# A change to a kernel

A Trainium2 kernel in raw Bass. Each change is traced through the code before it is run; then its result is given, and at the end why.

## The inputs

From the reference program:

~~~python
D_MODEL = 1024
BATCH = 1
SEQ = 512
DEPTH = 2
DEC_BATCH = 8
DEC_SEQ = 4
PAST_LEN = 2048
PAGE_SIZE = 128
HEAD_DIM = 64
EPS = 1e-6
ROPE_THETA = 10000.0
NEG_INF = -1e30
BIG = 1e9
FOX_HEADS = 8
FOX_WIDTH = FOX_HEADS * HEAD_DIM
FOX_QBLOCK = 128
FOX_GATE_BIAS = 4.0
POOL_WINDOWS = (2, 4, 8, 16)
POOL_GROUPS = len(POOL_WINDOWS)
POOL_WIDTH = D_MODEL - FOX_WIDTH
POOL_GROUP_CH = POOL_WIDTH // POOL_GROUPS
POOL_BUF = max(POOL_WINDOWS) - 1
AB_IN = 3 * FOX_WIDTH + FOX_HEADS + POOL_WIDTH
NSA_HEADS = D_MODEL // HEAD_DIM
NSA_KV_HEADS = 4
NSA_KV_WIDTH = NSA_KV_HEADS * HEAD_DIM
NSA_BRANCHES = 3
NSA_IN = NSA_HEADS * HEAD_DIM + 6 * NSA_KV_WIDTH + NSA_BRANCHES * NSA_HEADS
CMP_BLOCK = 32
CMP_STRIDE = 16
CMP_HIDDEN = 256
SEL_BLOCK = 64
SEL_TOPK = 16
WINDOW = 512
NSA_QBLOCK = 32
D_FF = ((8 * D_MODEL + 3 * 256 - 1) // (3 * 256)) * 256
N_AB = (DEPTH + 1) // 2
N_NSA = DEPTH // 2
kernel_name = 'fox_pool_nsa_adaln_decoder_step'
~~~

The reference program's inputs, by name, type and shape:

~~~text
x_prompt: float32 [1, 512, 1024]
x_sample: float32 [8, 4, 1024]
cache_fox_k: float32 [1, 160, 128, 8, 64]
cache_fox_v: float32 [1, 160, 128, 8, 64]
cache_fox_logf: float32 [1, 160, 128, 8]
state_pool: float32 [1, 8, 15, 512]
cache_nsa_kc: float32 [1, 160, 128, 4, 64]
cache_nsa_vc: float32 [1, 160, 128, 4, 64]
cache_nsa_ks: float32 [1, 160, 128, 4, 64]
cache_nsa_vs: float32 [1, 160, 128, 4, 64]
state_nsa_kw: float32 [1, 8, 512, 4, 64]
state_nsa_vw: float32 [1, 8, 512, 4, 64]
page_table: int32 [8, 16]
c_prompt: float32 [1, 1024]
c_sample: float32 [8, 1024]
w_mod: float32 [2, 1024, 6144]
b_mod: float32 [2, 6144]
norm_mix: float32 [2, 1024]
norm_ffn: float32 [2, 1024]
w_up: float32 [2, 1024, 5632]
w_down: float32 [2, 2816, 1024]
ab_w_in: float32 [1, 1024, 2056]
ab_b_fgate: float32 [1, 8]
ab_q_norm: float32 [1, 64]
ab_k_norm: float32 [1, 64]
ab_pool_map: float32 [1, 4, 128, 128]
ab_pool_scale: float32 [1, 512]
ab_w_out: float32 [1, 1024, 1024]
nsa_w_in: float32 [1, 1024, 2608]
nsa_b_gate: float32 [1, 48]
nsa_q_norm: float32 [1, 64]
nsa_k_norm: float32 [1, 3, 64]
nsa_cmp_pos_k: float32 [1, 32, 64]
nsa_cmp_w1_k: float32 [1, 2048, 256]
nsa_cmp_w2_k: float32 [1, 256, 64]
nsa_cmp_pos_v: float32 [1, 32, 64]
nsa_cmp_w1_v: float32 [1, 2048, 256]
nsa_cmp_w2_v: float32 [1, 256, 64]
nsa_w_out: float32 [1, 1024, 1024]
~~~

## The kernel

This version passes the check below. Parts that the changes do not touch are left out, as marked.

~~~python
from contextlib import ExitStack, contextmanager
import numpy as np
import concourse.bass as bass
from concourse import mybir
F32 = mybir.dt.float32
I32 = mybir.dt.int32
U32 = mybir.dt.uint32
F32R = mybir.dt.float32r
ALU = mybir.AluOpType
ACT = mybir.ActivationFunctionType
AX = mybir.AxisListType
ds = bass.ds
P = 128
D = 1024
KD = D // P
TP = 512
NB = 8
TS = 4
NS = NB * TS
NT = TP + NS
HALF = NT // 2
PT_TILES = TP // P
# ... lines 23 to 29 left out
FH = 8
DFF = 2816
KF = DFF // P
NSA_BR = 3
# ... lines 34 to 37 left out
NCMP_P = TP // STRIDE - 1
# ... lines 39 to 49 left out
def take(engine, semaphore, value=1):
# ... lines 51 to 54 left out
        self.engine, self.semaphore = engine, semaphore
# ... lines 56 to 59 left out
class Kernel:
# ... lines 61 to 65 left out
    def stage(self):
# ... lines 67 to 69 left out
        with ExitStack() as held:
# ... lines 71 to 73 left out
            def sem(name):
                made.append(held.enter_context(nc.semaphore(f"{name}_{number}")))
                return made[-1]
# ... lines 77 to 89 left out
    def setup(self, early_sem):
        nc, i = self.nc, self.i
        self.ps = self.top.enter_context(nc.psum_tensor("ps", [P, 8, 512], F32))
        ps = self.ps
# ... lines 94 to 98 left out
        self.ident, self.bd, self.rot, self.after, self.dmask = (part(P) for _ in range(5))
        self.cos, self.sin = part(NT), part(NT)
        self.spent = self.CN[:, off[0] - 2 * NT:off[0]]
# ... lines 102 to 110 left out
        self.X = self.keep("X", [P, KD, NT])
        self.H = self.keep("H", [P, KD, NT])
# ... lines 113 to 115 left out
        self.pages = self.keep("pages", [1, NB * PAST // PAGE], I32)
        self.n_pages = i["cache_fox_k"].shape[0]
# ... lines 118 to 124 stand in the diff
            XR = sb("XR", [P, 5, D])
# ... lines 126 to 132 stand in the diff
            with nc.Block() as block:
                @block.sync
                def _(sp):
# ... lines 136 to 150 left out
                    for n in range(KD):
                        self.mod_load(sp, work, n)
                    sp.dma_start(self.first_in[0], i["ab_w_in"][0:4 * P, 0:256].rearrange("(k p) n -> p k n", p=P)).then_inc(self.first_in[1], 16)
                    for n in range(6):
                        self.mod_load(sp, self.early, n)
# ... lines 156 to 158 left out
                @block.scalar
                def _(act):
# ... lines 161 to 170 stand in the diff
                    pe.wait_ge(vec_in, 16 * n_vec)
                    nc.tensor.transpose(ps[:, 0, 0:P], R1[:, :], self.ident)
                    for k in range(KD):
                        last = nc.tensor.transpose(ps[:, 1, k * NS:(k + 1) * NS], XR[0:NS, 4, k * P:(k + 1) * P], self.ident[0:NS, 0:NS])
# ... lines 175 to 201 stand in the diff
                    link(nc.vector.tensor_copy(CT[:, :], ps[:, 0, P:P + 82]))
                    link(nc.vector.tensor_copy(self.CV[:, :, 0:9], CT[:, 0:72].rearrange("p (v k) -> p k v", k=KD)))
# ... lines 204 to 208 left out
                    link(nc.vector.tensor_copy(PF[:, 0, :], PG[:, :]))
                    link(nc.vector.tensor_scalar(PF[:, 0, :], PF[:, 0, :], float(CPP), self.pmod, ALU.mult, ALU.add))
# ... lines 211 to 220 stand in the diff
                held.enter_context(self.nc.sbuf_tensor(name + "_pad", [P, pad // 4], F32))
            return held.enter_context(self.nc.sbuf_tensor(name, shape, F32))
    def mod_work(self, name, sem, MR, W, rounds, banks):
        d = dict(rounds=rounds, banks=banks, slots=W.shape[1], W=W, MR=MR)
        d["full"] = [sem(f"{name}_full{n}") for n in range(d["slots"])]
        return d | {x: sem(f"{name}_{x}") for x in ("used", "rows", "turned", "added")}
    def mod_load(self, engine, d, n):
        (l, r), k, s = d["rounds"][n // KD], n % KD, n % d["slots"]
        if n >= d["slots"]:
            engine.wait_ge(d["used"], n - d["slots"] + 1)
        engine.dma_start(d["W"][:, s, :], self.i["w_mod"][l, k * P:(k + 1) * P, r * 2048:(r + 1) * 2048]).then_inc(d["full"][s], 16)
    def mod_bite(self, pe, d, n):
        i, k, s = n // KD, n % KD, n % d["slots"]
        pe.wait_ge(d["full"][s], 16 * (n // d["slots"] + 1))
        for a in range(4):
            last = self.nc.tensor.matmul(self.ps[32 * a:32 * a + 32, d["banks"][i][0], :], self.CV[:, k, :],
                                         d["W"][:, s, a * 512:(a + 1) * 512], start=(k == 0), stop=(k == KD - 1), skip_group_check=True)
        last.then_inc(d["used"], 1)
    def mod_rows(self, act, d, i):
        act.wait_ge(d["used"], KD * (i + 1))
        if i:
            act.wait_ge(d["turned"], i)
        self.nc.scalar.copy(d["MR"], self.ps[:, d["banks"][i][0], :]).then_inc(d["rows"], 1)
    def mod_turn(self, pe, d, i):
        pe.wait_ge(d["rows"], i + 1)
        for j in range(4):
            last = self.nc.tensor.transpose(self.ps[:, d["banks"][i][1], j * P:(j + 1) * P], d["MR"][:, j * P:(j + 1) * P], self.ident)
        last.then_inc(d["turned"], 1)
    def mod_add(self, dve, d, i):
        l, r = d["rounds"][i]
        dve.wait_ge(d["turned"], i + 1)
        turns = self.ps[:, d["banks"][i][1], :].rearrange("p (j a v) -> p a j v", j=4, a=4)[:, :, :, 0:9]
        bias = self.VT[:, l * 48 + r * 16:l * 48 + (r + 1) * 16].rearrange("p (a j) -> p a j", a=4)
        self.nc.vector.tensor_tensor(self.mod[:, l, r * 16:(r + 1) * 16, :].rearrange("p (a j) v -> p a j v", a=4), turns,
                                     bias.unsqueeze(3).to_broadcast([P, 4, 4, 9]), ALU.add).then_inc(d["added"], 1)
    NORM_SEMS = ("ms", "v", "ln", "r", "decode", "h", "x_high", "x_cut", "kept")
    def norm_tiles(self, sb, sem, l, which, spare, root=None):
        mod = self.mod
        if root is None:
            S, V, R = spare + [sb(x, [P, NT])[:, :] for x in ("S", "V", "R")[len(spare):]]
        else:
            S, V, R = None, None, root
# ... lines 263 to 267 left out
    SQUARES, SUM = 6, 7
    def square(self, act, n, k):
        if k >= 2:
            act.wait_ge(n["added"], k - 1)
        self.nc.scalar.activation(self.H[:, self.SQUARES if k else self.SUM, :], self.X[:, k, :], ACT.Square).then_inc(n["sq"], 1)
    def add_square(self, dve, link, n, k):
        dve.wait_ge(n["sq"], k + 1)
        link(self.nc.vector.tensor_tensor(self.H[:, self.SUM, :], self.H[:, self.SUM, :], self.H[:, self.SQUARES, :], ALU.add))
        dve.sem_inc(n["added"], 1)
    def root_act(self, act, n):
        nc, s = self.nc, n["sem"]
# ... lines 279 to 285 left out
        last.then_inc(n["sem"]["ms"], 1)
    def root_dve(self, dve, link, n, meanwhile):
        s, V = n["sem"], n["V"]
        dve.wait_ge(s["ms"], 1)
        link(self.nc.vector.tensor_scalar(V.rearrange("p (h n) -> p h n", h=2), self.ps[:, 0:2, 0:HALF], 1.0 / D, EPS, ALU.mult, ALU.add))
        dve.sem_inc(s["v"], 1)
        meanwhile()
        dve.wait_ge(s["r"], 1)
        newton(self.nc, link, n["R"], V, n["S"])
    def norm_act(self, act, n, XH, keep, meal=None):
        nc, H, s = self.nc, self.H, n["sem"]
# ... lines 297 to 299 left out
        nc.scalar.copy(XH[:, :, TP:NT], H[:, :, TP:NT]).then_inc(s["x_high"], 1)
        for k in range(KD):
            act.wait_ge(s["h"], k + 1)
            nc.scalar.activation(XH[:, k, 0:TP], H[:, k, 0:TP], ACT.Identity, bias=n["sh"][:, k, 0:1]).then_inc(s["x_high"], 1)
            if meal and k == 1 and meal[3] == KD:
                self.mod_rows(act, meal[0], meal[3] // KD - 1)
        for k in range(KD if keep else 0):
            act.wait_ge(s["x_cut"], k + 2)
            nc.scalar.activation(H[:, k, 0:TP], H[:, k, 0:TP], ACT.Identity, bias=n["sh"][:, k, 0:1]).then_inc(s["kept"], 1)
    def norm_pe(self, pe, n, meal=None):
# ... lines 310 to 318 left out
    def norm_dve(self, dve, link, n, XH, XL, cut_first, meal=None):
        nc, ps, X, H, s = self.nc, self.ps, self.X, self.H, n["sem"]
# ... lines 321 to 337 left out
        for k in range(KD):
            nc.vector.scalar_tensor_tensor(H[:, k, 0:TP], X[:, k, 0:TP], A[:, k, 0:1], R[:, 0:TP], ALU.mult, ALU.mult).then_inc(s["h"], 1)
            if k == 0:
                dve.wait_ge(s["x_high"], 1)
                nc.vector.tensor_tensor(XL[:, :, TP:NT], H[:, :, TP:NT], XH[:, :, TP:NT].bitcast(F32), ALU.subtract).then_inc(s["x_cut"], 1)
# ... lines 343 to 355 left out
    def linear(self, name, w, K, blocks, x=None, out=None, residual=None, norm=None, first=None, meal=None, more=None, beside=None, squares=False, root=None):
        nc, ps = self.nc, self.ps
# ... lines 358 to 360 left out
        with self.stage() as (sb, sem):
# ... lines 362 to 365 left out
            n_ = self.norm_tiles(sb, sem, *norm, [out[:, 2 * blocks - x, :] for x in (1, 2, 3)], root) if norm else None
# ... lines 367 to 369 left out
            used = [sem(f"w_used{s}") for s in range(2)]
# ... lines 371 to 376 left out
            sums = {x: sem("x_" + x) for x in ("new", "sq", "added")} if squares else None
            with nc.Block() as block:
# ... lines 379 to 406 left out
                def _(pe):
                    def x_there(k):
                        if norm:
                            pe.wait_ge(n_["sem"]["x_cut"], k + 2)
# ... lines 411 to 414 left out
                    for part in range(2):
                        for k in range(KL):
# ... lines 417 to 422 left out
                            for m in range(2):
# ... lines 424 to 429 left out
                                elif k == KL - 1 and m == 1:
                                    last.then_inc(used[0], 1)
# ... lines 432 to 435 left out
                    for j in range(1, blocks):
                        for part in range(2):
                            take(pe, cut[part])
                            for m in range(2):
# ... lines 440 to 448 left out
                                elif m == 1:
                                    last.then_inc(used[0], 1)
# ... lines 451 to 453 left out
                def _(act):
# ... lines 455 to 460 left out
                    for j in range(blocks):
                        for m in range(2 if residual is None else 0):
                            take(act, done[m])
                            if m == 1:
                                act.sem_inc(used[1], 1)
                            nc.scalar.copy(out[:, 2 * j + m, :].rearrange("p (h n) -> p h n", h=2),
                                           ps[:, 2 * m:2 * m + 2, 0:HALF]).then_inc(pfree[m], 1)
                        for m in range(2 if squares else 0):
                            act.wait_ge(sums["new"], 2 * j + m + 1)
# ... lines 470 to 473 left out
                def _(dve):
# ... lines 475 to 494 left out
                    def add_block(c):
                        X, l, g = self.X, *residual
                        for m in range(2):
                            take(dve, done[m])
                            if m == 1:
                                dve.sem_inc(used[1], 1)
# ... lines 501 to 536 left out
    def swiglu(self, l, meal=None, more=None):
        nc, ps, H = self.nc, self.ps, self.H
        up = self.i["w_up"][l].rearrange("(k p) (u n) -> p k u n", p=P, u=2)
        down = self.i["w_down"][l]
        with self.stage() as (sb_a, sem_a):
# ... lines 542 to 544 left out
            with self.stage() as (sb, sem):
# ... lines 546 to 556 left out
                used = [sem(f"pair_used{s}") for s in range(2)]
# ... lines 558 to 587 left out
                            pe.wait_ge(n_["sem"]["x_cut"], k + 2)
# ... lines 589 to 650 left out
    def finish(self):
        nc, ps, X = self.nc, self.ps, self.X
        with self.stage() as (sb, sem):
            Y = sb("Y", [P, 5, D])
            tr, ev, st = sem("tr"), sem("ev"), sem("y_stored")
# ... lines 656 to 686 left out
class Forget:
    def __init__(self, kernel, PT, NC, EP):
        self.k, self.PT, self.NC, self.EP = kernel, PT, NC, EP
        self.sums = PT[:, 9, :]
# ... lines 691 to 693 left out
        self.norm = norm["sem"]
        self.WF, self.WP, self.FB = sb("WF", [P, KD, FH]), sb("WP", [P, KD, 32]), sb("FB", [FH, 1])
        self.LT, self.TOT, self.SAME = sb("LT", [P, 5, FH]), sb("TOT", [P, NB]), sb("SAMEf", [P, 32])
        self.w_in, self.w_made, self.pre, self.copied, self.reduced, self.x, self.soft, self.lf, self.tr, self.ev, self.st, self.tot, self.cr, self.ac = (
            sem("fg_" + n) for n in ("w_in", "w_made", "pre", "copied", "reduced", "x", "soft", "lf", "tr", "ev", "st", "tot", "cross", "act"))
# ... lines 699 to 702 left out
    def store(self, sp):
# ... lines 704 to 713 left out
        nc, ps, k_ = self.k.nc, self.k.ps, self.k
# ... lines 715 to 737 left out
        nc, ps = self.k.nc, self.k.ps
# ... lines 739 to 747 left out
    def vector(self, dve, link, j):
        nc, ps, k = self.k.nc, self.k.ps, self.k
# ... lines 750 to 779 left out
        if j == 6:
            dve.wait_ge(self.tr, 1)
# ... lines 782 to 788 left out
class Gates:
# ... lines 790 to 792 left out
    def tiles(self, sb, sem, norm):
        self.norm = norm["sem"]
        self.WG, self.BG, self.G, self.DG = sb("WG", [P, KD, self.M]), sb("BG", [self.M, 1]), sb("G", [self.M, NT]), sb("DGt", [self.M, self.M, NS])
        self.w_in, self.nb, self.pre, self.ex, self.g, self.tr, self.mm = (sem("bg_" + n) for n in ("w_in", "nb", "pre", "ex", "g", "tr", "mm"))
# ... lines 797 to 799 left out
    def store(self, sp):
# ... lines 801 to 803 left out
    def tensor(self, pe, j):
        nc, ps, M = self.k.nc, self.k.ps, self.M
# ... lines 806 to 813 left out
        if j == 4:
# ... lines 815 to 817 left out
            last.then_inc(self.tr, 1)
# ... lines 819 to 829 left out
    def vector(self, dve, link, j):
        nc, ps, M, G = self.k.nc, self.k.ps, self.M, self.G
# ... lines 832 to 834 left out
        if j == 3:
# ... lines 836 to 839 left out
            nc.vector.tensor_tensor(self.DG[:, :, :], self.k.ident[0:M, 0:M].unsqueeze(2).to_broadcast([M, M, NS]),
                                    G[:, TP:NT].unsqueeze(1).to_broadcast([M, M, NS]), ALU.mult).then_inc(self.g, 1)
        if j == 5:
            dve.wait_ge(self.tr, 1)
# ... lines 844 to 848 left out
class Mixers(Kernel):
    def head_norm(self, PT, tiles, rope, loads=None, meal=None):
        nc, ps, CT = self.nc, self.ps, self.CT
        N = len(tiles)
        J = (N + 3) // 4
# ... lines 854 to 856 left out
        with self.stage() as (sb, sem):
            SQ = sb("SQ", [P, RING, NT])
            V, R, T = sb("V", [P, NT]), sb("R", [P, NT]), sb("T", [P, NT])
            SUM, SPREAD, SAME = sb("SUM", [P, J, 32]), sb("SPREAD", [P, J, P]), sb("SAMEh", [P, 32])
            if rope:
                ROT, TA, TB = sb("ROT", [P, len(gains), P]), sb("TA", [P, 3, NT]), sb("TB", [P, 2, NT])
            made, sq, summed, v, ln, r, root, turned, b_done, rows, spread, scaled, added, dc = (sem("hn_" + n) for n in (
# ... lines 864 to 868 left out
            with nc.Block() as block:
# ... lines 870 to 874 left out
                def _(act):
                    for t, (c, _) in enumerate(tiles):
                        if t >= RING:
                            act.wait_ge(summed, t // RING)
                        nc.scalar.activation(SQ[:, t % RING, :], PT[:, c, :], ACT.Square).then_inc(sq, 1)
# ... lines 880 to 886 left out
                def _(pe):
                    def sums(j):
                        batch = range(4 * j, min(4 * j + 4, N))
                        pe.wait_ge(sq, batch[-1] + 1)
# ... lines 891 to 894 left out
                        last.then_inc(summed, 1)
# ... lines 896 to 912 left out
                    pe.wait_ge(root, 1)
# ... lines 914 to 924 left out
                def _(dve):
                    link = Chain(dve, dc)
                    def find_roots():
                        dve.wait_ge(summed, J)
                        link(nc.vector.tensor_scalar(halves(V[:, :]), two(0), 1.0 / HD, EPS, ALU.mult, ALU.add))
                        dve.sem_inc(v, 1)
                    def refine_roots():
                        dve.wait_ge(r, 1)
                        newton(nc, link, R[:, :], V[:, :], T[:, :])
                        dve.sem_inc(root, 1)
                    def cosine(t):
                        c, g = tiles[t]
                        if t >= 3:
                            dve.wait_ge(added, t - 2)
# ... lines 939 to 949 left out
                    if rope:
                        cosine(0)
                        for t, (c, _) in enumerate(tiles):
# ... lines 953 to 955 left out
                            if t >= 2:
                                dve.wait_ge(added, t - 1)
# ... lines 958 to 962 left out
                            dve.wait_ge(sq, t + 1)
                            dve.wait_ge(rows, t + 1)
                            dve.wait_ge(b_done, t + 1)
                            nc.vector.tensor_tensor(PT[:, c, :], TA[:, t % 3, :], TB[:, t % 2, :], ALU.add).then_inc(added, 1)
                        dve.wait_ge(added, N)
# ... lines 968 to 979 left out
    def to_tokens(self, PT, first, n, TOK, ring):
        nc, ps = self.nc, self.ps
        with self.stage() as (sb, sem):
            tr, ev = sem("tok_tr"), [sem("tok_ev_act"), sem("tok_ev_dve")]
# ... lines 984 to 988 left out
            def copy(engine, start):
                for u in range(start, len(units), 2):
                    t, q = units[u]
                    w = P if t < 4 else NS
                    engine.wait_ge(tr, u + 1)
# ... lines 994 to 998 left out
            with nc.Block() as block:
                @block.tensor
                def _(pe):
                    for u, (t, q) in enumerate(units):
# ... lines 1003 to 1007 left out
                        last.then_inc(tr, 1)
# ... lines 1009 to 1026 left out
    def pooling(self, PT, meal):
        nc, ps, i, o, H = self.nc, self.ps, self.i, self.o, self.H
        EX, NE = POOLW[-1] - 1, POOLW[-1] - 1 + TS
        with self.stage() as (sb, sem):
            UP = [sb(f"UP{n}", [P, 4, EX + TP]) for n in range(2)]
            US = [sb(f"US{n}", [P, 4, NB, NE]) for n in range(2)]
            SR, MAP, Dl = sb("SR", [NB * EX, 512]), sb("MAP", [P, 4, P]), sb("Dl", [P, 4, NT])
            UR = sb("UR", [NS, 2, 512])
            ld, tr, ev, mm, st, dc, dd = (sem("pl_" + n) for n in ("ld", "tr", "ev", "mm", "st", "dc", "d"))
            with nc.Block() as block:
                @block.sync
# ... lines 1038 to 1044 stand in the diff
                    sp.dma_start(o["pool_p"][0, 0], UR[0:EX, 0, :]).then_inc(st, 16)
                    for b in range(NB):
                        sp.dma_start(o["pool_s"][0, b, EX - TS:EX, :], UR[b * TS:(b + 1) * TS, 1, :]).then_inc(st, 16)
                    sp.wait_ge(st, 16 * (2 + NB))
                @block.tensor
                def _(pe):
                    for g in range(4):
                        nc.tensor.transpose(ps[0:EX, 1, g * P:(g + 1) * P], PT[:, 12 + g, TP - EX:TP], self.ident)
                        last = nc.tensor.transpose(ps[0:NS, 2, g * P:(g + 1) * P], PT[:, 12 + g, TP:NT], self.ident)
                    last.then_inc(tr, 1)
                    pe.wait_ge(ld, 32)
# ... lines 1056 to 1077 stand in the diff
                    dve.wait_ge(tr, 1)
                    nc.vector.tensor_copy(UR[0:EX, 0, :], ps[0:EX, 1, :])
# ... lines 1080 to 1083 left out
                    for g in range(4):
                        nc.vector.tensor_copy(US[0][:, g, :, EX:NE], PT[:, 12 + g, TP:NT].rearrange("p (b t) -> p b t", b=NB))
                    dve.wait_ge(tr, 2)
                    for g in range(4):
                        link(nc.vector.tensor_copy(US[0][:, g, :, 0:EX], ps[:, 0, g * P:g * P + NB * EX].rearrange("p (b t) -> p b t", b=NB)))
                    for g in range(4):
# ... lines 1090 to 1095 left out
                        dp, dsm = Dl[:, g, 0:TP], Dl[:, g, TP:NT].rearrange("p (b t) -> p b t", b=NB)
                        up, us = PT[:, 12 + g, 0:TP], PT[:, 12 + g, TP:NT].rearrange("p (b t) -> p b t", b=NB)
                        nc.vector.scalar_tensor_tensor(dp[:, RUN:], UP[c][:, g, EX + RUN:], 1.0 / POOLW[g], up[:, RUN:], ALU.mult, ALU.subtract)
                        nc.vector.scalar_tensor_tensor(dsm, US[c][:, g, :, EX:], 1.0 / POOLW[g], us, ALU.mult, ALU.subtract)
# ... lines 1100 to 1107 stand in the diff
                                                self.CT[:, 72 + g:73 + g], None, ALU.mult)
class Attention(Mixers):
    def prompt_tiles(self, sb, sem, n_units, key_slots):
        T = dict(QS=sb("QS", [P, 4, TP], F32R), P3=sb("P3", [P, 4, TP]), PTB=sb("PTB", [P, 3, PT_TILES, P]),
                 NM=sb("NM", [P, n_units]), RC=sb("RC", [P, 2, PT_TILES]), O=sb("O", [P, 2, PT_TILES, P]), T=sb("T", [P, 2, PT_TILES, HD]),
                 ID=sb("IDr", [P, P], F32R), MASK=sb("MASKr", [P, P], F32R), PC=sb("PC", [P, 3, P]))
        T["KT"] = [(sb(f"KH{n}", [P, w], F32R), sb(f"KL{n}", [P, w], F32R)) for n, w in enumerate(key_slots)]
# ... lines 1115 to 1121 stand in the diff
        TURN, COPY, PV, COMBINE, LAG = 2, 3, 4, 6, 9
        units = [(g, i) for g in range(len(groups)) for i in range(PT_TILES)]
        items, waiting = [], []
        for n, (g, i) in enumerate(units):
# ... lines 1126 to 1128 left out
            if i == PT_TILES - 1 and groups[g]["closes"]:
                waiting.append((len(items) + LAG, groups[g]["chunk"]))
# ... lines 1131 to 1135 left out
        by_dve = [groups[g]["n_keys"] == TP and i <= 1 for g, i in units]
        copies = [sum(1 for m in range(n + 1) if by_dve[m] == by_dve[n]) for n in range(len(units))]
        first_use, last_use = {}, {}
        for n, (g, i) in enumerate(units):
            for key in (("k", groups[g]["keyset"]), ("q", groups[g]["head"])):
                first_use.setdefault(key, place[n])
                last_use[key] = place[n]
        adds = [sum(1 for G in groups[:g + 1] if not G["first"]) for g in range(len(groups))]
        steps = len(items) + COMBINE + LAG
        key_at, slot_user, key_before = {}, {}, []
        for k, K in enumerate(keysets):
# ... lines 1147 to 1153 left out
        for h in range(len(heads)):
            query_at.setdefault(max(0, first_use["q", h] - 12, last_use["q", h - 4] + 1 if h >= 4 else 0), []).append(h)
        def dense(g):
            return groups[g]["n_keys"] == TP
        def width(g, i):
            return (i + 1) * P if dense(g) else groups[g]["n_keys"]
        def unit_of(step, skew):
            return unit_at.get(step - skew)
# ... lines 1162 to 1170 stand in the diff
                    if kind and made[step] >= S_BANKS:
                        pe.wait_ge(sems["bank_read"], made[step] - S_BANKS + 1)
                    bank = ps[:, made[step] % S_BANKS, :] if kind else None
                    if kind == "unit":
                        g, i = units[n]
                        G, w = groups[g], width(g, i)
# ... lines 1177 to 1181 left out
                        KH, KL = KT[keysets[G["keyset"]]["slot"]]
# ... lines 1183 to 1192 left out
                    elif kind == "out":
                        done = max(g for g in range(len(groups)) if groups[g]["chunk"] == n)
                        pe.wait_ge(sems["combined"], done + 1)
                        if adds[done]:
                            pe.wait_ge(sems["added"], adds[done])
# ... lines 1198 to 1215 left out
                    if n is not None:
# ... lines 1217 to 1222 left out
                        for j in range(tiles):
                            last = nc.tensor.matmul(out, PTB[:, n % 3, j, :] if dense(g) else PC[:, n % 3, :], groups[g]["value"](j), start=(j == 0), stop=(j == tiles - 1),
                                                    skip_group_check=True)
# ... lines 1226 to 1231 stand in the diff
                        g, i = units[n]
                        act.wait_ge(sems["turned"], n + 1)
# ... lines 1234 to 1249 left out
                    elif kind == "out":
                        act.wait_ge(sems["scores"], made[step] + 1)
                        nc.scalar.copy(outs[n], ps[:, made[step] % S_BANKS, :]).then_inc(sems["bank_read"], 1)
            @block.vector
            def _(dve):
                link = Chain(dve, sems["dc"])
                setup_dve(dve, link)
# ... lines 1257 to 1262 stand in the diff
                        KH, KL = KT[K["slot"]]
                        own, other, src, w = K["own"], K["other"], K["src"], K["src"].shape[-1]
# ... lines 1265 to 1280 left out
                    if kind == "unit":
                        dve.wait_ge(sems["scores"], made[step] + 1)
                        nc.vector.tensor_reduce(NM[:, n:n + 1], ps[:, made[step] % S_BANKS, 0:width(*units[n])], AX.X, ALU.max,
                                                negate=True).then_inc(sems["maxima"], 1)
                    n = unit_of(step, COMBINE)
                    if n is not None and units[n][1] == PT_TILES - 1:
                        g = units[n][0]
                        G = groups[g]
# ... lines 1289 to 1298 left out
                        else:
                            if adds[g] > 2:
                                dve.wait_ge(sems["added"], adds[g] - 2)
# ... lines 1302 to 1305 left out
            def _(pool):
                placed = summed = 0
                for step in range(steps):
                    for h in query_at.get(step, ()):
# ... lines 1310 to 1312 left out
                        if summed:
                            pool.wait_ge(sems["added"], summed)
# ... lines 1315 to 1321 left out
                    if n is not None and units[n][1] == PT_TILES - 1 and not groups[units[n][0]]["first"]:
# ... lines 1323 to 1326 left out
                        if summed:
                            pool.wait_ge(sems["added"], summed)
                        if placed:
                            pool.wait_ge(sems["queries"], placed)
                        summed = adds[g]
                        nc.gpsimd.tensor_tensor(dst, dst, T2[:, adds[g] % 2, :, :], ALU.add).then_inc(sems["added"], 1)
    def fox_prompt(self, PT, TOK, NC, store):
        nc, H = self.nc, self.H
        with self.stage() as (sb, sem):
            T, sems = self.prompt_tiles(sb, sem, FH * PT_TILES, [TP] * 3)
# ... lines 1337 to 1339 left out
            def setup(dve, link):
# ... lines 1341 to 1351 left out
            heads, keysets, groups = [], [], []
            for h in range(FH):
                c, e = h // 2, h % 2
                own, other = slice(e * HD, (e + 1) * HD), slice((1 - e) * HD, (2 - e) * HD)
                heads.append(dict(src=PT[own, c, 0:TP], own=own, other=other))
# ... lines 1357 to 1363 stand in the diff
    def start_out(self, sp, w, first):
        sp.dma_start(first[0], w[0:4 * P, 0:256].rearrange("(k p) n -> p k n", p=P)).then_inc(first[1], 16)
    def fox_decode(self, QN, VN, NC, EP, first):
        nc, ps, i, H = self.nc, self.ps, self.i, self.H
        R = FH * TS
# ... lines 1369 to 1372 left out
        S_BANK, NEW, TURN, TURN_NEW, OUT, HEADS, STATS = (0, 1), 2, 3, 4, 5, 6, 7
        with self.stage() as (sb, sem):
# ... lines 1375 to 1377 left out
            SN, NM, RS = sb("SN", [R, NS]), sb("NM", [P, 3]), sb("RS", [P, 2])
            PTT, PTN = sb("PTT", [P, 512]), sb("PTN", [NS, R])
            LEAST, ROW, W = sb("LEAST", [1, R]), sb("ROW", [1, P]), sb("W", [P, 3])
            O = sb("O", [P, 512])
            SEL, MASK, SAME = sb("SEL", [P, PAGES, R]), sb("MASK", [R, NB, NS]), sb("SAME", [P, P])
# ... lines 1383 to 1387 left out
            m_turned, row_ready, row_exp, spread, weighed, summed, share_read, dc = (sem("fd_" + n) for n in (
                "m_turned", "row_ready", "row_exp", "spread", "weighed", "summed", "share_read", "dc"))
# ... lines 1390 to 1404 left out
            with nc.Block(no_gpsimd_drain=True) as block:
# ... lines 1406 to 1416 left out
                def _(pe):
# ... lines 1418 to 1446 left out
                    def values(b):
# ... lines 1448 to 1451 left out
                        for n in range(PER):
# ... lines 1453 to 1455 left out
                            if n == 1:
                                pe.wait_ge(weighed, b + 1)
                                nc.tensor.matmul(ps[:, STATS, 129:130], SAME[:, :], W[:, 1:2], start=True, stop=True).then_inc(summed, 1)
# ... lines 1459 to 1496 left out
                def _(dve):
# ... lines 1498 to 1532 left out
                    def output(b):
                        dve.wait_ge(summed, b + 1)
# ... lines 1535 to 1538 left out
                        nc.vector.tensor_scalar(O[:, :], ps[:, OUT, :], W[:, 2:3], None, ALU.mult).then_inc(o_out, 1)
                    def by_heads(b):
                        dve.wait_ge(o_turned, b + 1)
                        heads = ps[:, HEADS, 0:4 * (R + 2 * TS)].rearrange("p (c x) -> p c x", c=4)
# ... lines 1543 to 1556 left out
    def fox_layer(self, late):
        def loads(sp):
            for n in range(3):
                self.mod_load(sp, late, n)
        with self.stage() as (sb0, sem0):
            first = sb0("RAWout", [P, 4, 256])[:, :, :], sem0("out_in")
            self.fox_mixer(first)
            self.linear("out", self.i["ab_w_out"][0], KD, 4, self.H, residual=(0, 16), first=first, more=loads, squares=True)
    def fox_mixer(self, first):
        nc = self.nc
        with self.stage() as (sb, _):
            NC, EP = sb("NC", [FH, NT]), sb("EP", [P, NB, PAGE])
            QN, VN = sb("QN", [P, 8, NS]), sb("VN", [NS, 512])
            with self.stage() as (sb2, sem2):
                PT, stored = sb2("PT", [P, 16, NT]), sem2("tok_stored")
                self.linear("in", self.i["ab_w_in"], KD, 8, out=PT, norm=(0, 0), meal=(self.early, 0, 4, 4), first=self.first_in, root=self.root,
# ... lines 1573 to 1581 stand in the diff
                    def _(dve):
                        nc.vector.tensor_copy(QN[:, :, :], PT[:, 0:8, TP:NT])
                        nc.vector.tensor_copy(VN[:, :], TOK[0:NS, 4, 512:1024])
            self.fox_decode(QN, VN, NC, EP, first)
class Trunk(Attention):
# ... lines 1587 to 1596 left out
    def prepare_compression(self, W1, W2, PB, PR, w_in, PT, TOK, QS, KN, VN, VE, meal):
        nc, ps = self.nc, self.ps
        with self.stage() as (sb, sem):
            PC, ROW = sb("PC", [P, 2, 16, 32]), sb("ROW", [P, 2 * 256])
            tr, ev, mm, zero = (sem("cw_" + n) for n in ("tr", "ev", "mm", "zero"))
            with nc.Block() as block:
                @block.sync
                def _(sp):
                    for q in range(2, 6):
                        self.mod_load(sp, meal, q)
                @block.tensor
                def _(pe):
# ... lines 1609 to 1613 left out
                    last.then_inc(tr, 1)
# ... lines 1615 to 1628 left out
                def _(dve):
                    nc.vector.memset(PC[:, :, :, :], 0.0).then_inc(zero, 1)
                    dve.wait_ge(tr, 1)
# ... lines 1632 to 1667 left out
    def cmp_gelu_act(self, act, s, c, v, n):
        w = 4 * (n - 1)
        for m in range(2):
            act.wait_ge(s["gx"], 2 * v + m + 1)
            self.nc.scalar.activation(c["UG"][:, m, 0:w], c["XG"][:, m, 0:w], ACT.Square).then_inc(s["gs"], 1)
# ... lines 1673 to 1693 left out
        nc, ps = self.nc, self.ps
# ... lines 1695 to 1709 left out
        nc, ps, n = self.nc, self.ps, TP // STRIDE
# ... lines 1711 to 1745 left out
    def nsa_prompt(self, PT, VE, GT, KCP, VCP, store):
        nc, H = self.nc, self.H
        with self.stage() as (sb, sem):
            T, sems = self.prompt_tiles(sb, sem, 16 * NSA_BR * PT_TILES, [TP, TP, NCMP_P + 1] * 2)
            VE_C, CM = sb("VE_C", [P, 4, HD + 1]), sb("CMr", [P, PT_TILES, NCMP_P + 1], F32R)
            def setup(dve, link):
# ... lines 1752 to 1761 left out
            heads, keysets, groups = [], [], []
# ... lines 1763 to 1778 left out
            self.prompt_attention(T, sems, groups, heads, keysets, [H[:, c, 0:TP] for c in range(8)], setup, store)
# ... lines 1780 to 1784 left out
    def nsa_compress(self, W2, PB, KC, VC, KS, ks_full):
        nc, ps, i = self.nc, self.ps, self.i
# ... lines 1787 to 1800 left out
        with self.stage() as (sb, sem):
# ... lines 1802 to 1807 left out
            high, cut, used, hidden, summed, squared, scaled, tanh, ready, projected, stored, dc = (sem("cc_" + n) for n in (
# ... lines 1809 to 1826 left out
            def slice_free(engine, u, k):
                if k < KU - 1:
                    engine.wait_ge(used, (KU - 1) * u + k + 1)
                else:
                    engine.wait_ge(hidden, 2 * u + 2)
            with nc.Block(no_gpsimd_drain=True) as block:
# ... lines 1833 to 1851 left out
                def _(pe):
# ... lines 1853 to 1869 left out
                    for u, (b, v) in enumerate(units):
                        if u >= 2:
                            pe.wait_ge(summed, 2 * (u - 1))
# ... lines 1873 to 1917 left out
                def _(dve):
                    link = Chain(dve, dc)
                    def store(j):
# ... lines 1921 to 1948 left out
    def nsa_decode(self, QS, KN, VN, GB, KC, VC, KS, ks_full, first):
        nc, ps, i, H = self.nc, self.ps, self.i, self.H
# ... lines 1951 to 1956 left out
        with self.stage() as (sb, sem):
# ... lines 1958 to 1964 left out
            NM, RS, TOP, BM = sb("NM", [P, NSA_BR]), sb("RS", [P, 6]), sb("TOP", [P, 2]), sb("BM", [P, 32])
# ... lines 1966 to 1979 left out
            with nc.Block(no_gpsimd_drain=True) as block:
# ... lines 1981 to 2015 left out
                def _(pe):
# ... lines 2017 to 2078 left out
                    def outs(x, t):
# ... lines 2080 to 2159 left out
                def _(dve):
# ... lines 2161 to 2224 left out
                    def output(r):
                        dve.wait_ge(s_probs, r + 1)
                        sums = RS[:, 2:6].rearrange("p (x a) -> p x a", a=2)
# ... lines 2228 to 2238 left out
                    def heads(r):
# ... lines 2240 to 2269 left out
    def nsa_mixer(self, first):
        nc, i, o = self.nc, self.i, self.o
        with self.stage() as (sb, _):
            QS, KN, VN = sb("QS", [P, 8, NS]), sb("KN", [P, 4, NS]), sb("VN", [NS, 512])
            GB = sb("GB", [P, 16, NSA_BR, NS])
            W2, PB = sb("W2", [P, 2, 2, HD]), sb("PB", [P, 2, 2])
            with self.stage() as (sb2, sem2):
                PT, GT = sb2("PT", [P, 20, NT]), sb2("GT", [P, PT_TILES, 48])
# ... lines 2278 to 2282 left out
                with self.stage() as (sbt, _):
                    W1 = sbt("W1", [P, 2, 16, 256])
                    slots = self.H[:, :, :].rearrange("p k n -> p (k n)")[:, 0:2 * 2048].rearrange("p (s n) -> p s n", n=2048)
# ... lines 2286 to 2299 left out
                def store(sp):
# ... lines 2301 to 2353 left out
_OUTS = [("y_prompt", (1, TP, D)), ("y_sample", (NB, TS, D))]
# ... lines 2355 to 2377 left out
def build(nc, arrays):
    ins = {n: nc.dram_tensor("in_" + n, list(a.shape), mybir.dt.from_np(a.dtype), kind="ExternalInput").ap() for n, a in arrays.items()}
    outs = {n: nc.dram_tensor("out_" + n, list(s), F32, kind="ExternalOutput").ap() for n, s in _OUTS}
# ... lines 2381 to 2391 left out
~~~

## The check

Each version is built for the chip and then run in the instruction-level simulator with its race detector on. The run must end, and the outputs must be finite and agree with the reference within bounds. A version can fail by a data race, a semaphore race, a deadlock, NaN or inf, wrong values, a read of memory that it has not written, or a refusal by the build. The simulator fills memory that was never written with NaN and refuses most reads of bytes that still belong to an earlier tile.

## Change 1, to the kernel above

~~~diff
--- before.py
+++ after.py
@@ -118,7 +118,7 @@
         self.root = self.beyond("Rfirst", [P, NT], EARLY - 4 * NT)[:, :]
         self.first_in = self.beyond("RAWfirst", [P, 4, 256], FIRST)[:, :, :], early_sem("first_in")
         self.early = self.mod_work("me", early_sem, *meal_tile(self.beyond("Wearly", [P, 512 + 6 * 2048], EARLY)),
-                                   [(0, 1), (0, 2), (1, 0)], [(7, 2), (6, 3), (7, 4)])
+                                   [(0, 1), (0, 2), (1, 0)], [(7, 2), (6, 3), (6, 7)])
         X, VT, CT, CN = self.X, self.VT, self.CT, self.CN
         with self.stage() as (sb, sem):
             R1, R2 = sb("R1", [P, P]), sb("R2", [82, P])
@@ -126,7 +126,7 @@
             PG, PF = sb("PG", [P, NB], I32), sb("PF", [P, 3, NB])
             vec_in, x_in, c_in, pg_in = sem("vec_in"), sem("x_in"), sem("c_in"), sem("pg_in")
             silu, tr, xev, dc, vectors = sem("silu"), sem("tr"), sem("xev"), sem("dc"), sem("vectors")
-            sums = {x: sem("x_" + x) for x in ("sq", "added")}
+            squared, summed = sem("squared"), sem("summed")
             root = dict(V=sb("V", [P, NT])[:, :], S=sb("S", [P, NT])[:, :], R=self.root, sem={x: sem("n_" + x) for x in ("ms", "v", "ln", "r")})
             work = self.mod_work("mod", sem, *meal_tile(sb("Wmod", [P, 512 + 8 * 2048])), [(0, 0)], [(4, 6)])
             n_vec = 15
@@ -161,10 +161,10 @@
                     act.wait_ge(vec_in, 16 * n_vec)
                     nc.scalar.activation(R2[0:72, :], R2[0:72, :], ACT.Silu).then_inc(silu, 1)
                     for k in range(KD):
-                        act.wait_ge(xev, KD + 1)
-                        self.square(act, sums, k)
+                        act.wait_ge(xev, k + 2)
+                        nc.scalar.activation(self.H[:, k, :], X[:, k, :], ACT.Square).then_inc(squared, 1)
+                    self.mod_rows(act, work, 0)
                     self.root_act(act, root)
-                    self.mod_rows(act, work, 0)
                 @block.tensor
                 def _(pe):
                     pe.wait_ge(c_in, 16)
@@ -175,27 +175,26 @@
                     last.then_inc(tr, 1)
                     for k in range(KD):
                         if k >= 6:
-                            pe.wait_ge(xev, k - 5)
+                            pe.wait_ge(xev, k - 4)
                         for t in range(4):
                             last = nc.tensor.transpose(ps[:, 2 + k % 6, t * P:(t + 1) * P], XR[:, t, k * P:(k + 1) * P], self.ident)
                         last.then_inc(tr, 1)
                     pe.wait_ge(silu, 1)
                     nc.tensor.transpose(ps[:, 0, P:P + 82], R2[:, :], self.ident[0:82, 0:82]).then_inc(tr, 1)
                     pe.wait_ge(vectors, 1)
-                    for n in range(3):
+                    for n in range(KD):
                         self.mod_bite(pe, work, n)
-                    pe.wait_ge(sums["added"], KD - 1)
+                    pe.wait_ge(summed, 1)
                     self.root_pe(pe, root)
-                    for n in range(3, KD):
-                        self.mod_bite(pe, work, n)
                     self.mod_turn(pe, work, 0)
                 @block.vector
                 def _(dve):
                     link = Chain(dve, dc)
+                    dve.wait_ge(tr, 1)
+                    nc.vector.tensor_copy(X[:, :, TP:NT], ps[:, 1, 0:KD * NS].rearrange("p (k n) -> p k n", k=KD)).then_inc(xev, 1)
                     for k in range(KD):
                         dve.wait_ge(tr, k + 2)
                         nc.vector.tensor_copy(X[:, k, 0:TP], ps[:, 2 + k % 6, :]).then_inc(xev, 1)
-                    nc.vector.tensor_copy(X[:, :, TP:NT], ps[:, 1, 0:KD * NS].rearrange("p (k n) -> p k n", k=KD)).then_inc(xev, 1)
                     dve.wait_ge(tr, KD + 2)
                     nc.vector.tensor_copy(VT[:, :], ps[:, 0, 0:P])
                     nc.vector.memset(self.CV[:, :, :], 0.0)
@@ -211,10 +210,12 @@
                     link(nc.vector.tensor_scalar(PF[:, 1, :], PF[:, 0, :], 2.0, None, ALU.mult))
                     link(nc.vector.tensor_scalar(PF[:, 2, :], PF[:, 1, :], 1.0, None, ALU.add))
                     link(nc.vector.tensor_copy(self.ids[:, :, :], PF[:, :, :]))
+                    H = self.H
                     for k in range(1, KD):
-                        self.add_square(dve, link, sums, k)
-                    self.root_dve(dve, link, root, lambda: None)
-                    self.mod_add(dve, work, 0)
+                        dve.wait_ge(squared, k + 1)
+                        link(nc.vector.tensor_tensor(H[:, self.SUM if k == KD - 1 else 0, :], H[:, 0, :], H[:, k, :], ALU.add))
+                    dve.sem_inc(summed, 1)
+                    self.root_dve(dve, link, root, lambda: self.mod_add(dve, work, 0))
     def beyond(self, name, shape, pad):
         with ExitStack() as held:
             if pad:
@@ -1038,7 +1039,7 @@
                 def _(sp):
                     sp.dma_start(SR[:, :], i["state_pool"][0].rearrange("b t c -> (b t) c")).then_inc(ld, 16)
                     sp.dma_start(MAP[:, :, :], i["ab_pool_map"][0].rearrange("g c e -> c g e")).then_inc(ld, 16)
-                    for q in range(meal[1] + meal[0]["slots"], 3 * KD):
+                    for q in range(meal[1] + meal[0]["slots"], meal[2] + meal[0]["slots"]):
                         self.mod_load(sp, meal[0], q)
                     sp.dma_start(o["pool_s"][0, :, 0:EX - TS, :], i["state_pool"][0, :, TS:EX, :]).then_inc(st, 16)
                     sp.wait_ge(ev, 1)
@@ -1056,22 +1057,19 @@
                     for g in range(4):
                         last = nc.tensor.transpose(ps[:, 0, g * P:g * P + NB * EX], SR[:, g * P:(g + 1) * P], self.ident[0:NB * EX, 0:NB * EX])
                     last.then_inc(tr, 1)
-                    for q in range(meal[1], 3 * KD):
-                        if q == 2 * KD + 4:
-                            self.mod_turn(pe, meal[0], 1)
+                    for q in range(meal[1], meal[2]):
                         self.mod_bite(pe, meal[0], q)
-                    self.mod_turn(pe, meal[0], 2)
+                    self.mod_turn(pe, meal[0], 1)
                     pe.wait_ge(dd, 1)
                     for g in range(4):
                         if g == 1:
-                            pe.wait_ge(meal[0]["added"], 3)
+                            pe.wait_ge(meal[0]["added"], 2)
                         for n in range(2):
                             last = nc.tensor.matmul(ps[:, 2 * g + n, 0:HALF], MAP[:, g, :], Dl[:, g, n * HALF:(n + 1) * HALF], start=True, stop=True)
                         last.then_inc(mm, 1)
                 @block.scalar
                 def _(act):
-                    for n in (1, 2):
-                        self.mod_rows(act, meal[0], n)
+                    self.mod_rows(act, meal[0], 1)
                 @block.vector
                 def _(dve):
                     link = Chain(dve, dc)
@@ -1100,8 +1098,7 @@
                         link(nc.vector.tensor_tensor(dp[:, 0:RUN], UP[c][:, g, EX:EX + RUN], self.rcount[:, g, :], ALU.mult))
                         link(nc.vector.tensor_tensor(dp[:, 0:RUN], dp[:, 0:RUN], up[:, 0:RUN], ALU.subtract))
                     dve.sem_inc(dd, 1)
-                    for n in (1, 2):
-                        self.mod_add(dve, meal[0], n)
+                    self.mod_add(dve, meal[0], 1)
                     for g in range(4):
                         dve.wait_ge(mm, g + 1)
                         nc.vector.tensor_scalar(H[:, 4 + g, :].rearrange("p (h n) -> p h n", h=2), ps[:, 2 * g:2 * g + 2, 0:HALF],
@@ -1115,7 +1112,7 @@
         names = ("consts", "queries", "q_high", "keys", "scores", "maxima", "bank_read", "turned", "out_act", "out_dve", "valued", "combined",
                  "added", "dc")
         return T, {n: sem("pa_" + n) for n in names}
-    def prompt_attention(self, T, sems, groups, heads, keysets, outs, setup_dve, store):
+    def prompt_attention(self, T, sems, groups, heads, keysets, outs, setup_dve, store, meal=None):
         nc, ps = self.nc, self.ps
         QS, P3, PTB, NM, RC, O, T2, ID, MASK, KT, PC = (T[n] for n in ("QS", "P3", "PTB", "NM", "RC", "O", "T", "ID", "MASK", "KT", "PC"))
         S_BANKS, T_BANK, O_BANK = 4, 4, 6
@@ -1162,9 +1159,16 @@
         with nc.Block() as block:
             @block.sync
             def _(sp):
+                for q in range(meal[1] + meal[0]["slots"], meal[2]) if meal else ():
+                    self.mod_load(sp, meal[0], q)
                 store(sp)
             @block.tensor
             def _(pe):
+                for q in range(meal[1], meal[2]) if meal else ():
+                    self.mod_bite(pe, meal[0], q)
+                if meal:
+                    self.mod_turn(pe, meal[0], 2)
+                    pe.wait_ge(meal[0]["added"], 3)
                 pe.wait_ge(sems["consts"], 1)
                 for step in range(steps):
                     kind, n = items[step] if step < len(items) else (None, None)
@@ -1226,6 +1230,8 @@
                         last.then_inc(sems["valued"], 1)
             @block.scalar
             def _(act):
+                if meal:
+                    self.mod_rows(act, meal[0], 2)
                 for step in range(steps):
                     n = unit_of(step, COPY)
                     if n is not None and not by_dve[n]:
@@ -1257,6 +1263,8 @@
                 nc.vector.tensor_copy(MASK[:, :], self.dmask)
                 link(nc.vector.tensor_copy(ID[:, :], self.ident))
                 dve.sem_inc(sems["consts"], 1)
+                if meal:
+                    self.mod_add(dve, meal[0], 2)
                 for step in range(steps):
                     for k in key_at.get(step, ()):
                         K = keysets[k]
@@ -1357,7 +1365,7 @@
                 keysets.append(dict(src=PT[own, 4 + c, 0:TP], own=own, other=other, slot=h % 3))
                 groups.append(dict(head=h, keyset=h, n_keys=TP, chunk=c, e=e, first=True, closes=e == 1, gate=None, bias=(SELB[:, h, :], B3),
                                    value=lambda j, h=h: VE[:, j, h, :]))
-            self.prompt_attention(T, sems, groups, heads, keysets, [H[:, c, 0:TP] for c in range(4)], setup, store)
+            self.prompt_attention(T, sems, groups, heads, keysets, [H[:, c, 0:TP] for c in range(4)], setup, store, (self.early, 16, 24))
     def gather(self, pool, table, col, where, dst, loaded):
         self.nc.gpsimd.indirect_dma_start(out=dst, out_offset=None, in_=where,
                                           in_offset=bass.IndirectOffsetOnAxis(ap=table[:, col:col + 1], axis=0)).then_inc(loaded, 16)
@@ -1573,9 +1581,9 @@
                             more=lambda sp: [self.mod_load(sp, self.early, n) for n in range(6, 10)], beside=Forget(self, PT, NC, EP))
                 TOK = sb2("TOK", [P, 5, 1024])
                 self.head_norm(PT, [(t, 76 + t // 4) for t in range(8)], False,
-                               lambda sp: [self.mod_load(sp, self.early, n) for n in range(10, 19)], (self.early, 4, 13))
+                               lambda sp: [self.mod_load(sp, self.early, n) for n in range(10, 15)], (self.early, 4, 9))
                 self.to_tokens(PT, 4, 8, TOK, 6)
-                self.pooling(PT, (self.early, 13))
+                self.pooling(PT, (self.early, 9, 16))
                 self.fox_prompt(PT, TOK, NC, lambda sp: self.store_tokens(sp, TOK, [("fox_k", 0, 512, 0), ("fox_v", 512, 512, 0)], stored))
                 with nc.Block() as block:
                     @block.vector
~~~

### Trace

1. Hunks in order.
 - `early` round 2 moves from banks (7, 4) to (6, 7).
 - Setup semaphores `sums` become `squared` and `summed`.
 - ACT squares into `H[:, k, :]` for all eight k on `xev >= k + 2`, with `mod_rows` ahead of `root_act`.
 - PE runs all eight bites before `root_pe`, and its `xev` threshold goes up by one.
 - DVE copies the X tail first, folds the squares itself, and puts `mod_add` inside `root_dve`.
 - `pooling` bites, rows, turn and add cover round 1 only.
 - `prompt_attention` gets a `meal`: loads, bites, turn, rows and add of round 2.
 - `fox_prompt` passes `(self.early, 16, 24)`. `head_norm` gets loads 10..14 and meal 4..9. `pooling` gets (9, 16).

2. Setup `xev`. The tail copy waits `tr >= 1`, which PE raises after the bank 1 transposes, and makes `xev` 1. Copy k then makes it k+2. PE at k=6 waits `xev >= 2`: tail plus X[0], so bank 2 has been read. At k=7 it waits 3, so bank 3 has been read. ACT at k=0 waits 2 and at k=7 waits 9, which is the total of increments. Each square reads both parts of X[:, k] after they are written.

3. Does the fold of squares read anything unwritten? At k=1, `squared >= 2`, H[0] = H[0]+H[1]. At k=4, `squared >= 5`, H[4] is added. At k=7, `squared >= 8`, the output is H[7] = H[0]+H[7], an equal in-place access. `SUM` is 7, the slot that the root helper uses. Each add goes through `link`, as the Trainium skill's VectorE page requires for a same-engine read-after-write. `summed` rises once, after the loop.

4. Can the setup engines circle? ACT does its squares, waits `used >= 8`, then copies bank 4. PE reaches eight bites with no wait on `summed`, then waits `summed`, runs `root_pe`, then turns on `rows >= 1`. DVE gets `ms`, raises `v`, waits `turned >= 1` in `mod_add`, then waits `r`. ACT has already given `rows` before `root_act`, so the turn needs nothing later than it. No cycle. Banks: root uses 0 and 1, bites 4, turns 6; `vectors` comes after every X copy on the DVE queue and behind `link` waits that cover those copies, so banks 4 and 6 have been evacuated.

5. Slot and count arithmetic of `early`, six slots. `head_norm` loads 10..14 wait `used` 5..9; bites 4..8 bring `used` to 9. Pooling loads `range(15, 22)`: load 15 waits 10, load 18 waits 13, load 21 waits 16; bites 9..15 bring `used` to 16. Fox loads `range(22, 24)` wait 17 and 18; bites 16..23 supply them. Every load 0..23 is issued once. The head_norm body that consumes its meal is left out.

6. Pooling banks. Round 1 accumulates in bank 6 and turns into bank 3. `mod_rows(…, 1)` waits `used >= 16` and `turned >= 1`. The matmuls of g=0 take banks 0 and 1; g=1 waits `added >= 2`, so bank 3 has been read and bank 6 copied before g=3 writes 6 and 7. Closed by `pe.wait_ge(meal[0]["added"], 2)`.

7. Fox banks. Bites go to bank 6 and turns to bank 7; the attention uses 0..3 for scores, from 4 for turns and from 6 for outputs. PE does not start attention until `added >= 3`. ACT waits `used >= 24`, PE waits `rows >= 3`, DVE waits `turned >= 3` after `consts`. `consts` needs only the DVE setup, so no cycle appears in the printed lines. `range(...) if meal else ()` is harmless for nsa, which passes no meal.

8. Where do the bytes of `early` live while fox runs? The tile comes from `self.beyond("Wearly", [P, 512 + 6 * 2048], EARLY)`: a pad is allocated, then the tile, and the `ExitStack` gives both back. Nothing reserves these 12800*4 = 51200 bytes; only the offset keeps later stages away. Before the change the last use was in `pooling`. Now it must also survive `fox_prompt`. EARLY's value is left out, so it has to be bounded.

9. Fox stack above the kept tensors, in bytes. RAWout 4096, NC 2176, EP 4096, QN 1024, VN 2048, PT 34816, TOK 20480: 68736. Pooling adds UP 16864, US 4864, SR 2048, MAP 2048, Dl 8704, UR 4096 = 38624, so 107360. `prompt_tiles` instead adds QS 8192, P3 8192, PTB 6144, NM 128, RC 32, O 4096, T 2048, ID and MASK 1024, PC 1536, three key pairs 12288 = 43680, so 112416. Then come the tiles of the left-out lines: `VE[:, j, h, :]` over 4 tiles, 8 heads and probably 65 columns is 8320, `SELB[:, h, :]` over 8 heads probably 4096, and B3 about 2048. That is near 126880, about 19 KiB higher than pooling.

10. How high can EARLY be? The Trainium skill's SBUF page gives about 208 KiB usable, 212992 bytes. Kept tensors: X and H 34816, five constant squares 2560, cos and sin 4352, VT 512, CT 328, and mod 2*48*9*4 = 3456 at least, so about 46000. EARLY + 51200 + 46000 <= 212992 gives EARLY <= about 115800. Fox needs about 126880. Even with only X, H and the constants counted (41728), EARLY <= 120064. The tops overlap by several KiB: `MR`, slot 0 and probably part of slot 1. The exact tile depends on the left-out constant and allocations.

11. What meets there? Load 18 goes to slot 18 % 6 = 0 and is issued in pooling, with no completion wait before the block ends; its `full` wait is in fox's bite 18. The topmost fox tiles are the ones `setup_dve` writes at the head of the vector stream. That stream waits on no bite before `setup_dve(dve, link)` among the printed lines, while PE reads slot 0 in bite 18, and the DMA may still be landing. Nothing orders the DVE write against that DMA write or PE read. ACT's `mod_rows(…, 2)` also writes `MR` onto those bytes after the setup has filled them. On a chip wrong values could follow as well, but here the race detector meets the unordered pair first.

12. Weighing. Semaphores, banks and counts all close. The one open place is the extended life of the unreserved `Wearly` bytes under fox's larger tile set; the sum says they overlap, with some doubt from EARLY and three shapes left out. The forecast is an unordered pair in SBUF between fox's setup writes and the early weights.

Verdict before the run: it fails with a data race (chance of passing: 38 in 100).

### Result

The version failed with a data race.

~~~text
RaceCondition: Single-core race (core 0)
WRITE(VE_10) without proper synchronization with prior op WRITE(Wearly) that updates me_full0_1 to 64, but this WRITE only waited on me_full0_1 >= 48. The prior op is SDMA packets on HWDGE queue of SP (qSPDynamicHW) engines 0,1,2,3,4,5,6,7,8,9,10,11,12,13,14,15 (#64 on engine 0).
Prior Instruction I-2160 :  SP DMACopy wait:S[me_used_1]>=13 out=[dt.float32@Wearly_set+512:[[12800, 128], [1, 2048]]] in=[dt.float32@in_w_mod_set+7864320:[[6144, 128], [1, 2048]]] queue=qSPDynamicHW mode=Copy oob_is_err=True cce_op=AluOpType.bypass single_packet=False ant_dge_precooked=True  update:S[me_full0_1]+=16
Current Instruction I-3050 : DVE TensorCopy out=[dt.float32@VE_10_set:[[2080, 128], [65, 32], [1, 64]]] in=[dt.float32@TOK_5_set+512:[[5120, 128], [1024, 4], [1, 512]]] 
~~~

## Trying a fix

Step 11 found it: I-2160 is load 18 (`used` >= 13), raising `me_full0` to 64; I-3050, the setup write of `VE_10`, knows only 48. One repair is to put fox's DVE writes after round 2's last use, through `turned` >= 3, with `mod_add` before `setup_dve`.

~~~diff
--- before.py
+++ after.py
@@ -1260,10 +1260,10 @@
             def _(dve):
                 link = Chain(dve, sems["dc"])
+                if meal:
+                    self.mod_add(dve, meal[0], 2)
                 setup_dve(dve, link)
                 nc.vector.tensor_copy(MASK[:, :], self.dmask)
                 link(nc.vector.tensor_copy(ID[:, :], self.ident))
                 dve.sem_inc(sems["consts"], 1)
-                if meal:
-                    self.mod_add(dve, meal[0], 2)
                 for step in range(steps):
                     for k in key_at.get(step, ()):
~~~

`turned` >= 3 follows bites 16 to 23, the `MR` copy and its turns, so DVE setup and key writes come after every load and read of `Wearly`. None of those needs `consts`, so no circle appears. The Pool's query tiles lie below pooling's old top, hence likely clear of `Wearly`. Left-out writes by another engine, or a fault hidden later, are the remaining risk; the order itself looks closed. Chance of passing: 80 in 100.

The patched version passed the check.

The run confirms that `mod_add` before `setup_dve` closes the race, and the check met no second fault; the patched version was not run on a chip. The patch cures: DVE's fox writes now wait `turned` >= 3, and round 2 stays in fox. It gives up the overlap of DVE's fox setup with round 2. That the Pool's query tiles clear `Wearly` rested on left-out lines.

## Why change 1 failed

The deciding rule comes from the run's message: a write over a DMA's destination must be ordered after that DMA's data has landed, here after its full count. It must also come after the reads of the data, here those of bite 18, which the message does not name. The Trainium skill's DMA page agrees that only the full completion count says the data has landed.

Before the change `pooling` finished all rounds, its `mod_add` for n in (1, 2) included, so fox tiles could reuse the bytes.

A chip could be harmed, depending on timing: VE values could overwrite weights before bite 18 reads them, or the DMA could overwrite VE (not run).

The trace in hindsight. The forecast was right. Steps 8 to 11 decided it: the unreserved `Wearly` bytes, the space bound, then load 18 in slot 0 against the `setup_dve` write.

Steps 9 and 10 rested on unprinted lines: EARLY, the allocation order, and the shapes of VE, SELB and B3. The message confirms VE at 2080 floats, 8320 bytes. Step 11's guess is borne out as far as VE_10: a DVE copy writes it and it reaches slot 0; whether it is the topmost tile is not shown.

The second fault in step 11, `mod_rows` writing `MR` over fox tiles already filled, was not shown by a run. In the patched version the `MR` copy comes before every DVE write of fox. The setup, semaphore and bank changes stand in that version, which passed as a whole.

To carry over. When a change carries the use of a buffer kept only by a fixed offset into a later stage, add up that stage's tiles against the offset and ask which wait orders each pending load, and each read of it, before the stage's first writes.
